# A change to a kernel

A Trainium2 kernel in raw Bass. Each change is traced through the code before it is run; then its result is given, and at the end why.

## The inputs

From the reference program:

~~~python
D_MODEL = 2048
BATCH = 1
SEQ = 512
DEPTH = 1
DEC_BATCH = 8
DEC_SEQ = 4
PAST_LEN = 2048
PAGE_SIZE = 128
N_HEADS = 8
N_KV_HEADS = 4
Q_PER_KV = N_HEADS // N_KV_HEADS
HEAD_DIM = 64
ROT_DIM = HEAD_DIM // 4
ROPE_THETA = 500000.0
Q_BLOCK = 128
ATT_WIDTH = N_HEADS * 2 * HEAD_DIM
KV_WIDTH = N_KV_HEADS * 2 * HEAD_DIM
LRU_WIDTH = 1024
LRU_BLOCKS = 8
LRU_BLOCK_W = LRU_WIDTH // LRU_BLOCKS
CONV_W = 4
LRU_C = 8.0
N_KEYS = 128
N_EXPERTS = N_KEYS * N_KEYS
PEER_HEADS = 8
PEER_TOPK = 16
PEER_KEY_DIM = 256
PEER_HALF = PEER_KEY_DIM // 2
PEER_POS_BLOCK = 128
RMS_EPS = 1e-6
OFF_Q = ATT_WIDTH
OFF_K = OFF_Q + KV_WIDTH
OFF_V = OFF_K + KV_WIDTH
OFF_L = OFF_V + LRU_WIDTH
OFF_GA = OFF_L + D_MODEL
IN_WIDTH = OFF_GA + D_MODEL
kernel_name = 'hybrid_diffattn_rglru_peer_step'
F32 = jnp.float32
~~~

The reference program's inputs, by name, type and shape:

~~~text
x_prompt: float32 [1, 512, 2048]
x_sample: float32 [8, 4, 2048]
cache_k: float32 [1, 160, 128, 4, 128]
cache_v: float32 [1, 160, 128, 4, 128]
state_conv: float32 [1, 8, 3, 1024]
state_h: float32 [1, 8, 1024]
page_table: int32 [8, 16]
norm1_g: float32 [1, 2048]
w_in: float32 [1, 2048, 7168]
lambda_q1: float32 [1, 64]
lambda_k1: float32 [1, 64]
lambda_q2: float32 [1, 64]
lambda_k2: float32 [1, 64]
subln_g: float32 [1, 128]
conv_w: float32 [1, 4, 1024]
conv_b: float32 [1, 1024]
lru_wa: float32 [1, 8, 128, 128]
lru_ba: float32 [1, 1024]
lru_wx: float32 [1, 8, 128, 128]
lru_bx: float32 [1, 1024]
lru_lambda: float32 [1, 1024]
w_att_up: float32 [1, 1024, 2048]
w_lru_up: float32 [1, 1024, 2048]
w_out: float32 [1, 2048, 2048]
norm2_g: float32 [1, 2048]
peer_wq: float32 [1, 2048, 2048]
peer_k1: float32 [1, 128, 128]
peer_k2: float32 [1, 128, 128]
peer_u: float32 [1, 16384, 2048]
peer_v: float32 [1, 16384, 2048]
final_g: float32 [2048]
~~~

## The kernel

This version passes the check below. Parts that the changes do not touch are left out, as marked.

~~~python
from contextlib import ExitStack, contextmanager
import numpy as np
import concourse.bass as bass
from concourse import mybir
F32 = mybir.dt.float32
I32 = mybir.dt.int32
U32 = mybir.dt.uint32
ALU = mybir.AluOpType
ACT = mybir.ActivationFunctionType
AX = mybir.AxisListType
P = 128
D = 2048
DC = D // P
SEQ, NB, NT = 512, 8, 4
TB = SEQ // P
NS = NB * NT
# ... lines 17 to 20 left out
LW, LB = 1024, 8
CW = 4
PAST, PAGE = 2048, 128
NK, PH, TOPK = 128, 8, 16
# ... lines 25 to 28 left out
HC = 256
COL_Q, COL_K, COL_V, COL_L, COL_GA, COL_GL = 0, 1024, 1536, 2048, 3072, 5120
NEG = -1e30
C_ID, C_CAUSAL, C_NEW, C_COMB, C_CS, C_ISC, C_REP, C_IOTA, C_ONE, C_PAGE, C_SEL, C_TOK = (
    0, 128, 256, 384, 448, 528, 530, 562, 690, 818, 819, 835)
C_END = 839
# ... lines 35 to 46 left out
    for tb in range(TB + 1):
# ... lines 48 to 62 left out
        self.eng, self.sem, self.n = eng, sem, 0
    def did(self, ins):
        ins.then_inc(self.sem, 1)
        self.n += 1
        return ins
    def settle(self):
        self.eng.wait_ge(self.sem, self.n)
TBS = [[0, 1], [2, 3, 4]]
GN = [256, 256 + NS]
# ... lines 72 to 82 stand in the diff
            return ctx.enter_context(nc.semaphore(name))
        AREA = 53100
        area = ctx.enter_context(nc.sbuf_tensor("area", [P, AREA], F32))
        PS = ctx.enter_context(nc.psum_tensor("PS", [P, 8, 512], F32))
        def at(off, words, spec=None, **dims):
            assert off + words <= AREA
            v = area[:, off:off + words]
            return v.rearrange(spec, **dims) if spec else v
        RING_AT, XN_AT, H0_AT, E0_AT = 0, 12288, 16384, 20480
        W_AT, X1_AT, L_AT, F_AT = 21312, 29504, 34112, 36416
        A_AT, KV_AT, K_AT = 44560, 46864, AREA - 1500
        assert K_AT == 51600
        ring = [at(RING_AT + s * D, D) for s in range(RING)]
        Xn = [at(XN_AT + s * D, D) for s in range(2)]
        h0 = at(H0_AT, 2 * D, "p (b n) -> p b n", b=2)
        h1 = at(X1_AT, 3 * D, "p (b n) -> p b n", b=3)
        eid0 = at(E0_AT, 256).bitcast(I32)
        gate0 = at(E0_AT + 256, 256)
        acts0 = at(E0_AT + 512, 256)
        W = at(W_AT, 8192, "p (s k n) -> p s k n", s=2, k=DC)
# ... lines 103 to 109 left out
        const = at(K_AT, C_END)
# ... lines 111 to 119 left out
        rstd = small(5)
# ... lines 121 to 125 left out
        stats = small(64)
        carry = small(LB * 4, "p (n c) -> p n c", n=LB)
# ... lines 128 to 135 left out
        steps_v = Steps(nc.vector, sem("vector_steps"))
        out_done = sem("out_done")
        outs = [0]
        def store(eng, dst, src):
            eng.dma_start(dst, src).then_inc(out_done, 16)
            outs[0] += 1
        w_in = io["w_in"][0].rearrange("(k p) n -> p k n", p=P)
# ... lines 143 to 145 left out
        w_q = io["peer_wq"][0].rearrange("(k p) n -> p k n", p=P)
# ... lines 147 to 152 left out
        def load_w(sp_, a, src):
            sp_.dma_start(W[:, a], src).then_inc(s_w[a], 16)
            loads[a] += 1
        def wait_w(pe, a):
            taken[a] += 1
            pe.wait_ge(s_w[a], 16 * taken[a])
# ... lines 159 to 167 stand in the diff
        for c in range(N_COLS):
            earlier = [e for e in range(c) if SLOT[e] == SLOT[c]]
            NTH.append(len(earlier) + 1)
            LAST.append(earlier[-1] if earlier else None)
        def end_of(table, tb):
            return max(c for c in range(N_COLS) if COLS[c][:2] == (table, tb)) + 1
        def slot_col(tile0, tile1, tb, j):
            tile, first = (tile0, tb * P) if tb < 2 else (tile1, (tb - 2) * P)
            return tile[:, first + j:first + j + 1]
        def fetch_rows(g_, upto):
            for c in range(fetched[0], min(upto, N_COLS)):
# ... lines 179 to 184 stand in the diff
                fetched[0] = c + 1
        def use_rows(v, upto):
            for c in range(used[0], upto):
                table, tb, j = COLS[c]
                row, act = ring[SLOT[c]], slot_col(acts0, acts1, tb, j)
                v.wait_ge(s_row[SLOT[c]], 16 * NTH[c])
                if table == 0:
                    v.tensor_tensor_reduce(row, row, Xn[(0, 1, 0, 1, 0)[tb]], 1.0, 0.0, ALU.mult, ALU.add,
                                           act).then_inc(s_used, 1)
                else:
                    dst = (h0[:, 0], None, None, h1[:, 1], Xn[1])[tb]
                    if c:
                        v.wait_ge(s_used, c)
                    v.scalar_tensor_tensor(dst, row, act, dst, ALU.mult, ALU.add).then_inc(s_used, 1)
                used[0] = c + 1
        def use_some(v, n):
            use_rows(v, used[0] + n)
        def act_cols(tile0, tile1, tb):
            n = P if tb < TB else NS
            tile, first = (tile0, tb * P) if tb < 2 else (tile1, (tb - 2) * P)
            return tile[:, first:first + n]
        gelus = [0]
        def gelu(act, tb):
            act.wait_ge(s_used, end_of(0, tb))
            a = act_cols(acts0, acts1, tb)
            act.activation(a, a, ACT.Gelu).then_inc(s_gelu, 1)
        def coefs(v, tb):
            gelus[0] += 1
            v.wait_ge(s_gelu, gelus[0])
            a = act_cols(acts0, acts1, tb)
            steps_v.did(v.tensor_tensor(a, a, act_cols(gate0, gate1, tb), ALU.mult))
            steps_v.settle()
# ... lines 217 to 287 left out
        def xnT_part(tb, d):
            g, first = (0, tb * P) if tb < 2 else (1, (tb - 2) * P)
# ... lines 290 to 292 left out
        with block_() as block:
# ... lines 294 to 305 left out
            def _(act):
# ... lines 307 to 316 left out
                act.activation(lam2, stats[:, 0:2], ACT.Exp).then_inc(s_lame, 1)
# ... lines 318 to 349 left out
        s_xc, s_gate, s_sig, s_la = sem("xc_ready"), sem("gates_psum"), sem("gates"), sem("log_a")
# ... lines 351 to 355 left out
        s_S, s_nb, s_p, s_dg = sem("scores"), sem("neg_max"), sem("exp"), sem("diagonals")
# ... lines 357 to 367 left out
        s_xr, s_o, s_hadd = sem("x_again"), sem("out_tile"), sem("h_tile")
# ... lines 369 to 375 stand in the diff
        xlP = at(41024, LB * 259, "p (n t) -> p n t", n=LB)
# ... lines 377 to 434 left out
        def stage1(g, columns):
            n_, tbs, nb, q0 = GN[g], TBS[g], NBG[g], 8 * NB0[g]
# ... lines 437 to 590 left out
        last = at(W_AT + 3840, LB * 36, "p (n c) -> p n c", n=LB)
# ... lines 592 to 710 left out
                    def scores(it):
                        h, qb = its[it]
                        if it >= 3:
                            pe.wait_ge(s_p, b0 + it - 2)
                        for c in range(2):
                            ins = pe.matmul(PS[:, c + 2 * (it % 3), 0:(qb + 1) * P], qT[g][64 * c:64 * c + 64, h, q_cols(qb)],
                                            kT[64 * c:64 * c + 64, h // 2, 0:(qb + 1) * P], start=True, stop=True)
                        ins.then_inc(s_S, 1)
# ... lines 719 to 961 left out
        def stage5(g, columns):
# ... lines 963 to 968 left out
            with block_() as block:
# ... lines 970 to 1029 left out
                def _(v):
# ... lines 1031 to 1043 left out
                    for i in range(NCH):
                        use_some(v, columns)
                        for x in range(2):
                            b = 2 * (i % 2) + x
                            dst = mT[g][:, 2 * i + x, :]
                            v.wait_ge(s_up, 16 * g + 2 * i + x + 1)
                            v.tensor_tensor(dst, sga[:, b, 0:n_], PS[:, b, 0:n_], ALU.mult).then_inc(s_mA, 1)
                            steps_v.did(v.tensor_tensor(sgl[:, b, 0:n_], sgl[:, b, 0:n_], PS[:, 4 + b, 0:n_], ALU.mult))
                            steps_v.settle()
                            v.tensor_tensor(dst, dst, sgl[:, b, 0:n_], ALU.add).then_inc(s_mB, 1)
        def stage6(g, columns):
            tbs, nb, o0 = TBS[g], NBG[g], 8 * NB0[g]
            h = (h0, h1)[g]
            with block_() as block:
# ... lines 1058 to 1088 left out
                def _(v):
# ... lines 1090 to 1092 left out
                    for c in range(NCH):
                        use_some(v, columns)
                        for i, tb in enumerate(tbs):
                            k = c * nb + i
# ... lines 1097 to 1104 stand in the diff
        def stage7(g, columns):
            tbs = TBS[g]
            h = (h0, h1)[g]
# ... lines 1108 to 1111 left out
            with block_() as block:
                @block.sync
                def _(sp_):
                    for a in range(2):
                        sp_.dma_start(kk[:, a, :], io[f"peer_k{a + 1}"][0]).then_inc(s_kk, 16)
                @block.scalar
                def _(act):
                    squares(act)
                    act.wait_ge(s_kkt, g + 1)
                    act.activation(kkT, PS[:, 4, 0:2 * NK].rearrange("p (a n) -> p a n", a=2), ACT.Copy).then_inc(s_kke, 1)
# ... lines 1122 to 1138 left out
                def _(pe):
                    pe.wait_ge(s_kk, 32 * (g + 1))
                    for a in range(2):
                        ins = pe.transpose(PS[:, 4, a * NK:(a + 1) * NK], kk[:, a, :], ident)
                    ins.then_inc(s_kkt, 1)
# ... lines 1144 to 1153 stand in the diff
            S2 = room(nb * 2 * NK, "p (b u n) -> p b u n", b=nb, u=2)
            cand = room(nb * SUMS, "p (b m) -> p b m", b=nb)
            cand2 = room(nb * SUMS, "p (b m) -> p b m", b=nb)
# ... lines 1157 to 1163 left out
            selp = room(32 * nb, "p (a m) -> p a m", a=2).bitcast(U32)
            selpf = room(32 * nb, "p (a m) -> p a m", a=2)
            pick = room(32 * nb, "p (a m) -> p a m", a=2)
# ... lines 1167 to 1178 stand in the diff
            with block_() as block:
                @block.sync
# ... lines 1181 to 1214 stand in the diff
                        if c:
                            scores(c - 1)
                @block.scalar
                def _(act):
# ... lines 1219 to 1240 stand in the diff
                        for i, u in tiles:
                            did(v.max_index(idx[:, i, u, 0:8], vals[:, i, u, 0:8], ks[i][:, u]))
# ... lines 1243 to 1249 stand in the diff
                        for i, u in tiles:
                            did(v.max_index(idx[:, i, u, 8:16], vals[:, i, u, 8:16], S2[:, i, u, :]))
# ... lines 1252 to 1271 left out
                        v.tensor_tensor(rel, best, best[:, :, 0:1].broadcast_to([P, nb, 16]), ALU.subtract).then_inc(s_rel, 1)
# ... lines 1273 to 1283 left out
                        for u in range(2):
# ... lines 1285 to 1289 left out
                            did(v.tensor_tensor(picked.rearrange("p (b k) i -> p b k i", b=nb),
                                                eq.rearrange("p (b k) i -> p b k i", b=nb),
                                                idxf[:, :, u, :].unsqueeze(2).broadcast_to([P, nb, 16, 16]), ALU.mult))
                            settle()
                            did(v.tensor_reduce(pick[:, u, :], picked, AX.X, ALU.add))
# ... lines 1295 to 1332 stand in the diff
        cut = at(49568, 2 * P, "p (a n) -> p a n", a=2).bitcast(U32)
# ... lines 1334 to 1346 stand in the diff
            order = [0, 1, 2, 4, 3]
# ... lines 1348 to 1353 stand in the diff
                if tb == 4:
                    act.wait_ge(s_sum, 1)
                    src = PS[0:np_, 0:4, :].rearrange("p a n -> p (a n)")
                else:
                    if tb in DENSE:
                        act.wait_ge(s_summed, 4)
                    else:
                        act.wait_ge(s_used, end_of(1, tb))
                    src = own(tb)
                if n:
                    act.wait_ge(s_root2, n)
                act.activation(junk2[0:np_], src, ACT.Square, accum_out=fsq[0:np_, tb:tb + 1]).then_inc(s_ysq, 1)
                act.wait_ge(s_ysq, n + 1)
                act.activation(frs[0:np_, tb:tb + 1], fsq[0:np_, tb:tb + 1], ACT.Sqrt, bias=eps[0:np_],
                               scale=1.0 / D).then_inc(s_root2, 1)
            with block_() as block:
                @block.sync
# ... lines 1371 to 1387 stand in the diff
                        store(sp_, yp[tb] if tb < TB else io["y_sample"].rearrange("b t d -> (b t) d"), own(tb))
                    sp_.wait_ge(out_done, 16 * outs[0])
                @block.gpsimd
                def _(g_):
# ... lines 1392 to 1397 stand in the diff
                            ins = act.activation(lists[:, a, P * b:P * (b + 1)], PS[:, 4, a * P:(a + 1) * P],
                                                 ACT.Copy, scale=scale)
                        ins.then_inc(s_lists, 1)
                        act.wait_ge(s_lists, b + 1)
                    def differences(k, t):
                        if k >= 2:
                            act.wait_ge(s_spread, k - 1)
# ... lines 1405 to 1411 left out
                    def keep(k, t):
                        act.wait_ge(s_spread, k + 1)
# ... lines 1414 to 1417 left out
                        ins.then_inc(s_kept, 1)
                    def build(half, blocks):
                        todo = batches(half, blocks)
# ... lines 1421 to 1426 left out
                    def take_sums(half):
                        act.wait_ge(s_chunk, NH1 * (half + 1))
# ... lines 1429 to 1441 stand in the diff
                    gelu(act, 4)
                    take_sums(1)
                    for n in range(5):
# ... lines 1445 to 1450 stand in the diff
                            pe.transpose(PS[:, 4, a * P:(a + 1) * P], cutf[:, a, :], ident)
                        pe.transpose(PS[:, 4, 2 * P:3 * P], act_cols(acts0, acts1, DENSE[b]), ident).then_inc(s_cutT, 1)
                    def build(half, blocks):
                        for k, t in batches(half, blocks):
                            pe.wait_ge(s_hot2, k + 1)
                            pe.wait_ge(s_hot1, k + 1)
                            if k >= 4:
                                pe.wait_ge(s_kept, k - 3)
# ... lines 1459 to 1461 left out
                            ins.then_inc(s_spread, 1)
                    def products(half):
                        pe.wait_ge(s_kept, 64 * (half + 1))
# ... lines 1465 to 1467 left out
                        for i in range(NH1):
                            n = NH1 * half + i
                            pe.wait_ge(s_vin[n % 3], 16 * (n // 3 + 1))
                            for b in range(2):
                                for q in range(4):
# ... lines 1473 to 1478 stand in the diff
                    build(0, [1])
# ... lines 1480 to 1486 left out
                    pe.wait_ge(s_used, end_of(1, 4))
                    for n in range(4):
                        ins = pe.matmul(PS[0:NS, n, :], const[:, C_REP:C_REP + NS], Xn[1][:, 512 * n:512 * (n + 1)],
                                        start=False, stop=True)
                    ins.then_inc(s_sum, 1)
# ... lines 1492 to 1501 stand in the diff
                        if k >= 2:
                            v.wait_ge(s_spread, k - 1)
                        at1 = iota[:, NH1 * half:NH1 * (half + 1)].unsqueeze(1).broadcast_to([P, 4, NH1])
                        did(v.tensor_tensor(hot1[:, k % 2], at1, lists[:, 0, t:t + 4].unsqueeze(2).broadcast_to([P, 4, NH1]),
                                            ALU.is_equal))
                        settle()
                        v.tensor_tensor(hot1[:, k % 2], hot1[:, k % 2],
                                        lists[:, 2, t:t + 4].unsqueeze(2).broadcast_to([P, 4, NH1]), ALU.mult).then_inc(s_hot1, 1)
                    def finish(n):
# ... lines 1511 to 1515 left out
                        src = own(tb) if tb < TB else PS[0:np_, 0:4, :].rearrange("p a n -> p (a n)")
                        v.scalar_tensor_tensor(own(tb), src, frs[0:np_, tb:tb + 1], fgb[0:np_],
# ... lines 1518 to 1559 stand in the diff
                    for n in range(4):
# ... lines 1561 to 1563 left out
        for g in range(2):
# ... lines 1565 to 1568 left out
                stage4(14, 6)
# ... lines 1570 to 1576 stand in the diff
        'lru_wx', 'lru_bx', 'lru_lambda', 'w_att_up', 'w_lru_up', 'w_out', 'norm2_g', 'peer_wq', 'peer_k1',
        'peer_k2', 'peer_u', 'peer_v', 'final_g']
# ... lines 1579 to 1581 left out
def kernel(**inputs):
# ... lines 1583 to 1585 left out
    arrays, io = {}, {}
    for name in _INS + ['const']:
        a = np.ascontiguousarray(inputs[name]) if name != 'const' else shape_constants()
        arrays[f"in_{name}_dram"] = a
        io[name] = nc.dram_tensor(f"in_{name}_dram", a.shape, mybir.dt.from_np(a.dtype), kind="ExternalInput").ap()
    for name, shape in _OUTS.items():
        io[name] = nc.dram_tensor(f"out_{name}_dram", shape, F32, kind="ExternalOutput").ap()
# ... lines 1593 to 1595 left out
~~~

## The check

Each version is built for the chip and then run in the instruction-level simulator with its race detector on. The run must end, and the outputs must be finite and agree with the reference within bounds. A version can fail by a data race, a semaphore race, a deadlock, NaN or inf, wrong values, a read of memory that it has not written, or a refusal by the build. The simulator fills memory that was never written with NaN and refuses most reads of bytes that still belong to an earlier tile.

## Change 1, to the kernel above

~~~diff
--- before.py
+++ after.py
@@ -72,11 +72,11 @@
 NBG = [2, 3]
 NB0 = [0, 2]
 RING, RING2 = 6, 5
-SEGS = ((0, 0, 0, 128), (0, 1, 0, 128), (1, 0, 0, 96), (0, 2, 0, 128), (1, 0, 96, 32), (0, 3, 0, 128),
-        (0, 4, 0, 32), (1, 4, 0, 32), (1, 3, 0, 128))
+SEGS = ((0, 0, 0, 128), (0, 1, 0, 128), (1, 0, 0, 128), (0, 2, 0, 128), (0, 3, 0, 128), (0, 4, 0, 32),
+        (1, 4, 0, 32), (1, 3, 0, 128))
 COLS = [(table, tb, j0 + j) for table, tb, j0, n in SEGS for j in range(n)]
 N_COLS = len(COLS)
-RING_END = 352
+RING_END = 384
 def build_trunk(nc, io):
     with ExitStack() as ctx:
         def sem(name):
@@ -159,9 +159,10 @@
         s_row = [sem(f"row_slot{s}_in") for s in range(RING)]
         s_used = sem("rows_used")
         s_gelu = sem("gelu")
-        eid1 = at(F_AT, GN[1]).bitcast(I32)
-        gate1 = at(F_AT + 288, GN[1])
-        acts1 = at(F_AT + 576, GN[1])
+        eid1 = at(44608, GN[1]).bitcast(I32)
+        gate1 = at(44608 + GN[1], GN[1])
+        acts1 = at(44608 + 2 * GN[1], GN[1])
+        s_route = sem("late_heads_routed")
         fetched, used = [0], [0]
         SLOT = [c % RING if c < RING_END else (c - RING_END) % RING2 for c in range(N_COLS)]
         NTH, LAST = [], []
@@ -179,6 +180,8 @@
                 table, tb, j = COLS[c]
                 if LAST[c] is not None:
                     g_.wait_ge(s_used, LAST[c] + 1)
+                if tb >= 2 and table == 0 and j % 16 == 0:
+                    g_.wait_ge(s_route, (0, PH, 2 * PH)[tb - 2] + j // 16 + 1)
                 g_.indirect_dma_start(ring[SLOT[c]], None, io[("peer_u", "peer_v")[table]][0],
                                       bass.IndirectOffsetOnAxis(ap=slot_col(eid0, eid1, tb, j), axis=0)
                                       ).then_inc(s_row[SLOT[c]], 16)
@@ -369,7 +372,7 @@
         s_kk, s_kkt, s_kke = sem("peer_keys_in"), sem("peer_keys_T"), sem("peer_keys_sbuf")
         s_qp, s_qpe = sem("query_tile"), sem("query_evac")
         s_ks, s_l1, s_rel, s_gexp = sem("key_scores"), sem("key_scores_read"), sem("gate_logits"), sem("gate_exp")
-        s_z4, s_g2 = sem("spare_rows_set"), sem("norm2_gain_in")
+        s_g2 = sem("norm2_gain_in")
         s_gf, s_eps, s_ysq, s_root2, s_y, s_sum = (sem("final_gain_in"), sem("eps_set"), sem("y_squares"),
                                                   sem("y_root"), sem("y_ready"), sem("samples_summed"))
         qk = at(F_AT, 3 * 1536, "p (b n) -> p b n", b=3)
@@ -1097,8 +1100,8 @@
                             v.wait_ge(s_o, o0 + k + 1)
                             dst = h[:rows(tb), i, HC * c:HC * (c + 1)]
                             v.tensor_tensor(dst, dst, PS[:rows(tb), k % 8, 0:HC], ALU.add).then_inc(s_hadd, 1)
-        kkT = at(45376, 2 * NK, "p (a n) -> p a n", a=2)
-        kk = at(45120, 2 * P, "p (a n) -> p a n", a=2)
+        kkT = at(46368, 2 * NK, "p (a n) -> p a n", a=2)
+        kk = at(46112, 2 * P, "p (a n) -> p a n", a=2)
         xsc = at(41024, 2 * D, "p (b n) -> p b n", b=2)
         gfb = at(41024, D)
         xn2T = mT
@@ -1144,10 +1147,9 @@
                     for i, tb in enumerate(tbs):
                         turn(pe, i, tb, xsc[:rows(tb), i % 2, :])
         SUMS = 8 * 16 + 8
-        def stage8(g):
-            tbs, nb, n_ = TBS[g], NBG[g], GN[g]
-            h = (h0, h1)[g]
-            at_ = [(0, KV_AT)[g]]
+        def stage8():
+            tbs, nb, n_ = TBS[0], NBG[0], GN[0]
+            at_ = [0]
             def room(words, spec=None, **dims):
                 at_[0] += words
                 return at(at_[0] - words, words, spec, **dims)
@@ -1167,12 +1169,8 @@
             rel = room(16 * nb, "p (b k) -> p b k", b=nb)
             gexp = room(16 * nb, "p (b k) -> p b k", b=nb)
             gsum = room(nb)
-            eidS = room(P).bitcast(I32)
-            gateS = room(P)
-            assert at_[0] <= (12288, K_AT)[g]
+            assert at_[0] <= 12288
             qc = at(43072, 2 * 2 * n_, "p (a u t) -> p a u t", a=2, u=2)
-            eidT = (eid0, room(256).bitcast(I32) if g else None)[g]
-            gateT = (gate0, room(256) if g else None)[g]
             def key_scores(c, i, u=slice(0, 2)):
                 bank = 4 + 2 * (c % 2) + i // 2
                 return PS[:, bank, (i % 2) * 2 * NK:(i % 2 + 1) * 2 * NK].rearrange("p (u n) -> p u n", u=2)[:, u]
@@ -1181,34 +1179,31 @@
                 def _(sp_):
                     sp_.dma_start(gfb, io["norm2_g"][0].partition_broadcast(P)).then_inc(s_g2, 16)
                     for c in range(2, PH):
-                        sp_.wait_ge(s_qp, 16 * g + 2 * (c - 1))
+                        sp_.wait_ge(s_qp, 2 * (c - 1))
                         load_w(sp_, c % 2, w_q[:, :, HC * c:HC * (c + 1)])
-                    if g == 0:
-                        for a in range(2):
-                            sp_.wait_ge(s_qp, 2 * (PH - 1 + a))
-                            load_w(sp_, a, w_in[:, :, COL_L + HC * a:COL_L + HC * (a + 1)])
+                    for a in range(2):
+                        sp_.wait_ge(s_qp, 2 * (PH - 1 + a))
+                        load_w(sp_, a, w_in[:, :, COL_L + HC * a:COL_L + HC * (a + 1)])
                 @block.tensor
                 def _(pe):
                     def queries(c):
                         wait_w(pe, c % 2)
                         for u in range(2):
                             if c >= 2:
-                                pe.wait_ge(s_qpe, 16 * g + 2 * (c - 2) + u + 1)
+                                pe.wait_ge(s_qpe, 2 * (c - 2) + u + 1)
                             for d in range(DC):
                                 ins = pe.matmul(PS[:, 2 * (c % 2) + u, 0:n_], W[:, c % 2, d, u * P:(u + 1) * P],
-                                                xn2T[g][:, d, :], start=d == 0, stop=d == DC - 1)
+                                                xn2T[0][:, d, :], start=d == 0, stop=d == DC - 1)
                             ins.then_inc(s_qp, 1)
                     def scores(c):
-                        pe.wait_ge(s_qpe, 16 * g + 2 * c + 2)
+                        pe.wait_ge(s_qpe, 2 * c + 2)
                         if c >= 2:
-                            pe.wait_ge(s_l1, 8 * g + c - 1)
+                            pe.wait_ge(s_l1, c - 1)
                         for i, tb in enumerate(tbs):
                             for u in range(2):
                                 ins = pe.matmul(key_scores(c, i, u)[0:rows(tb)], qc[:, c % 2, u, i * P:i * P + rows(tb)],
                                                 kkT[:, u, :], start=True, stop=True)
                         ins.then_inc(s_ks, 1)
-                    if g:
-                        pe.wait_ge(s_z4, 1)
                     for c in range(PH + 1):
                         if c < PH:
                             queries(c)
@@ -1219,22 +1214,18 @@
                     for c in range(PH + 1):
                         if c < PH:
                             for u in range(2):
-                                act.wait_ge(s_qp, 16 * g + 2 * c + u + 1)
+                                act.wait_ge(s_qp, 2 * c + u + 1)
                                 act.activation(qc[:, c % 2, u, :], PS[:, 2 * (c % 2) + u, 0:n_], ACT.Copy).then_inc(s_qpe, 1)
                         if c:
-                            act.wait_ge(s_rel, 8 * g + c)
+                            act.wait_ge(s_rel, c)
                             act.activation(gexp, rel, ACT.Exp).then_inc(s_gexp, 1)
                 @block.vector
                 def _(v):
                     did, settle = steps_v.did, steps_v.settle
                     tiles = [(i, u) for i in range(nb) for u in range(2)]
-                    if g:
-                        for c in range(2):
-                            ins = v.memset(key_scores(c, 2), 0.0)
-                        ins.then_inc(s_z4, 1)
                     for head in range(PH):
                         ks = [key_scores(head, i) for i in range(nb)]
-                        v.wait_ge(s_ks, 8 * g + head + 1)
+                        v.wait_ge(s_ks, head + 1)
                         for i, u in tiles:
                             did(v.max(vals[:, i, u, 0:8], ks[i][:, u]))
                         settle()
@@ -1243,7 +1234,7 @@
                         for i, u in tiles:
                             ins = v.match_replace(S2[:, i, u, :], vals[:, i, u, 0:8], ks[i][:, u], -3e38)
                         ins.then_inc(s_l1, 1)
-                        v.wait_ge(s_l1, 8 * g + head + 1)
+                        v.wait_ge(s_l1, head + 1)
                         for i, u in tiles:
                             did(v.max(vals[:, i, u, 8:16], S2[:, i, u, :]))
                         settle()
@@ -1295,38 +1286,23 @@
                         settle()
                         pk = pick.rearrange("p u (b k) -> p u b k", b=nb)
                         cols = slice(16 * head, 16 * head + 16)
-                        did(v.scalar_tensor_tensor(eidT.rearrange("p (b m) -> p b m", b=2)[:, :, cols],
+                        did(v.scalar_tensor_tensor(eid0.rearrange("p (b m) -> p b m", b=2)[:, :, cols],
                                                    pk[:, 0, 0:2], float(NK), pk[:, 1, 0:2], ALU.mult, ALU.add))
-                        if g:
-                            did(v.scalar_tensor_tensor(eidS[0:NS, cols], pk[0:NS, 0, 2], float(NK),
-                                                       pk[0:NS, 1, 2], ALU.mult, ALU.add))
-                        v.wait_ge(s_gexp, 8 * g + head + 1)
+                        v.wait_ge(s_gexp, head + 1)
                         did(v.tensor_reduce(gsum, gexp, AX.X, ALU.add))
                         settle()
                         did(v.reciprocal(gsum, gsum))
                         settle()
-                        did(v.tensor_tensor(gateT.rearrange("p (b m) -> p b m", b=2)[:, :, cols],
+                        did(v.tensor_tensor(gate0.rearrange("p (b m) -> p b m", b=2)[:, :, cols],
                                             gexp[:, 0:2], gsum[:, 0:2].unsqueeze(2).broadcast_to([P, 2, 16]), ALU.mult))
-                        if g:
-                            did(v.tensor_tensor(gateS[0:NS, cols], gexp[0:NS, 2],
-                                                gsum[0:NS, 2:3].broadcast_to([NS, 16]), ALU.mult))
-                        settle()
-                    if g:
-                        v.wait_ge(s_qp, 32)
-                        did(v.tensor_copy(eid1[:, 0:256], eidT))
-                        did(v.tensor_copy(gate1[:, 0:256], gateT))
-                        for q in range(4):
-                            for src, dst in ((eidS, eid1), (gateS, gate1)):
-                                did(v.tensor_copy(dst[NS * q:NS * (q + 1), 256:288], src[0:NS, NS * q:NS * (q + 1)]))
-                        settle()
-                    else:
-                        v.wait_ge(s_g2, 16)
-                        for b in range(2):
-                            did(v.scalar_tensor_tensor(Xn[b], h[:, b, :], rstd[:, b:b + 1], gfb, ALU.mult, ALU.mult))
-                        settle()
+                        settle()
+                    v.wait_ge(s_g2, 16)
+                    for b in range(2):
+                        did(v.scalar_tensor_tensor(Xn[b], h0[:, b, :], rstd[:, b:b + 1], gfb, ALU.mult, ALU.mult))
+                    settle()
         DENSE = (1, 2)
         NH1 = NK // 2
-        spread = [at(o, 32 * 256, "p (i t) -> p i t", i=32) for o in (W_AT, 37280)]
+        spread = [at(o, 32 * 256, "p (i t) -> p i t", i=32) for o in (W_AT, F_AT)]
         lists = at(35648, 3 * 256, "p (a t) -> p a t", a=3)
         hot2 = at(49568, 2 * 4 * NK, "p (b t n) -> p b t n", b=2, t=4)
         hot1 = at(50592, 2 * 4 * NH1, "p (b t n) -> p b t n", b=2, t=4)
@@ -1334,13 +1310,33 @@
         cutf = at(49568 + 2 * P, 2 * P, "p (a n) -> p a n", a=2)
         vrows = [at(o, D) for o in (45472, 47520, RING2 * D)]
         iota = const[:, C_IOTA:C_IOTA + NK]
-        fgb = at(43072, D)
+        fgb = Xn[0]
         junk2 = at(W_AT, D)
+        score3 = at(XN_AT + D, PH * 2 * NK, "p (c u n) -> p c u n", c=PH, u=2)
+        scoreS = [at(o, 2 * NK, "p (u n) -> p u n", u=2) for o in (K_AT + C_CAUSAL, 51104)]
+        prm_at = K_AT + C_END
+        left = at(E0_AT + 256, 2 * NK, "p (u n) -> p u n", u=2)
+        same = at(E0_AT + 256, 256, "p (m i) -> p m i", i=16)
+        picked1 = at(prm_at, 256, "p (m i) -> p m i", i=16)
+        best1 = at(prm_at + 256, 16)
+        sel1 = at(prm_at + 272, 16).bitcast(U32)
+        pick1 = at(prm_at + 288, 32, "p (a m) -> p a m", a=2)
+        cand1 = at(51360, SUMS)
+        vals1 = at(51360 + SUMS, 32, "p (u k) -> p u k", u=2)
+        idx1 = at(51392 + SUMS, 32, "p (u k) -> p u k", u=2).bitcast(U32)
+        idxf1 = at(51424 + SUMS, 32, "p (u k) -> p u k", u=2)
+        cand1b = at(K_AT + C_COMB, SUMS)
+        selp1 = stats[:, 0:32].rearrange("p (a m) -> p a m", a=2).bitcast(U32)
+        selpf1 = stats[:, 32:64].rearrange("p (a m) -> p a m", a=2)
+        gsum1 = carry.rearrange("p n c -> p (n c)")[:, 0:8]
+        qc1 = at(43072, 2 * 2 * GN[1], "p (a u t) -> p a u t", a=2, u=2)
         s_cut, s_cutT, s_lists = sem("list_parts"), sem("list_parts_T"), sem("lists_by_slot")
         s_diff, s_hot2, s_hot1 = sem("i2_differences"), sem("i2_one_hot"), sem("i1_coefficients")
-        s_spread, s_kept, s_xn = sem("spread_psum"), sem("spread_sbuf"), sem("g1_rows_normed")
+        s_spread, s_kept, s_xn = sem("spread_psum"), sem("spread_sbuf"), sem("third_block_rows")
         s_vin = [sem(f"v_chunk{n}_in") for n in range(3)]
         s_chunk, s_summed = sem("v_chunk_used"), sem("dense_sums_sbuf")
+        s_score3, s_g2s, s_g2b = sem("late_scores_sbuf"), sem("gain_for_samples"), sem("gain_for_block_3")
+        s_logits, s_exps = sem("late_gate_logits"), sem("late_gate_exp")
         def stage9():
             def own(tb):
                 return (h0[:, 0], h0[:, 1], h1[:, 0], h1[:, 1], h1[0:NS, 2])[tb]
@@ -1348,6 +1344,9 @@
             def batches(half, blocks):
                 first = 0 if half == 0 and blocks[0] == 0 else 32 if half == 0 else 64
                 return [(first + k, 128 * blocks[0] + 4 * k) for k in range(32 * len(blocks))]
+            def scores_at(c, i):
+                bank, first = 4 + 2 * (c % 2) + (i > 0), (i == 2) * 2 * NK
+                return PS[:, bank, first:first + 2 * NK].rearrange("p (u n) -> p u n", u=2)
             def root(act, n):
                 tb = order[n]
                 np_ = rows(tb)
@@ -1371,17 +1370,25 @@
                 def _(sp_):
                     def chunk(n):
                         sp_.dma_start(vrows[n % 3], io["peer_v"][0][NK * n:NK * (n + 1), :]).then_inc(s_vin[n % 3], 16)
+                    sp_.dma_start(gfb, io["norm2_g"][0].partition_broadcast(P)).then_inc(s_g2, 16)
+                    for c in range(2, PH):
+                        sp_.wait_ge(s_qp, 16 + 2 * (c - 1))
+                        load_w(sp_, c % 2, w_q[:, :, HC * c:HC * (c + 1)])
+                    sp_.wait_ge(s_ks, 2 * PH)
                     chunk(0)
                     chunk(1)
-                    sp_.wait_ge(s_used, RING_END - 4)
+                    sp_.wait_ge(s_used, RING_END)
                     chunk(2)
                     sp_.wait_ge(s_used, end_of(0, 2))
-                    sp_.dma_start(Xn[0][0:NS], io["norm2_g"][0].partition_broadcast(NS)).then_inc(s_g2, 16)
+                    sp_.dma_start(Xn[0][0:NS], io["norm2_g"][0].partition_broadcast(NS)).then_inc(s_g2s, 16)
+                    sp_.wait_ge(s_route, 2 * PH)
+                    sp_.dma_start(Xn[1], io["norm2_g"][0].partition_broadcast(P)).then_inc(s_g2b, 16)
                     for n in range(3, NK):
                         sp_.wait_ge(s_chunk, n - 2)
                         chunk(n)
-                    sp_.wait_ge(s_chunk, NK)
-                    sp_.dma_start(fgb, io["final_g"].partition_broadcast(P)).then_inc(s_gf, 16)
+                        if n == NK - 4:
+                            sp_.wait_ge(s_used, end_of(0, 4))
+                            sp_.dma_start(fgb, io["final_g"].partition_broadcast(P)).then_inc(s_gf, 16)
                     yp = io["y_prompt"][0].rearrange("(b p) d -> b p d", p=P)
                     for n, tb in enumerate(order):
                         sp_.wait_ge(s_y, n + 1)
@@ -1392,6 +1399,15 @@
                     fetch_rows(g_, N_COLS)
                 @block.scalar
                 def _(act):
+                    def keep_scores(c):
+                        act.wait_ge(s_ks, 8 + c + 1)
+                        q = slice(NS * (c % 4), NS * (c % 4 + 1))
+                        act.activation(score3[:, c], scores_at(c, 1), ACT.Copy)
+                        act.activation(scoreS[c // 4][q], scores_at(c, 2)[q], ACT.Copy).then_inc(s_score3, 1)
+                    def gate_exp(tb):
+                        act.wait_ge(s_logits, tb - 1)
+                        gates = act_cols(gate0, gate1, tb)
+                        act.activation(gates, gates, ACT.Exp).then_inc(s_exps, 1)
                     def by_slot(b):
                         act.wait_ge(s_cutT, b + 1)
                         for a, scale in ((0, 1.0), (1, -1.0), (2, 1.0)):
@@ -1429,13 +1445,23 @@
                         for b, dst in enumerate((h0[:, 1], h1[:, 0])):
                             act.activation(dst, PS[:, 4 * b:4 * b + 4, :].rearrange("p a n -> p (a n)"),
                                            ACT.Copy).then_inc(s_summed, 1)
+                    for c in range(PH + 1):
+                        if c < PH:
+                            for u in range(2):
+                                act.wait_ge(s_qp, 16 + 2 * c + u + 1)
+                                act.activation(qc1[:, c % 2, u, :], PS[:, 2 * (c % 2) + u, 0:GN[1]], ACT.Copy).then_inc(s_qpe, 1)
+                        if c:
+                            keep_scores(c - 1)
                     act.wait_ge(s_eps, 1)
                     act.wait_ge(s_xn, 1)
+                    gate_exp(2)
                     by_slot(0)
                     build(0, [0])
                     gelu(act, 2)
                     by_slot(1)
                     build(0, [1])
+                    gate_exp(3)
+                    gate_exp(4)
                     take_sums(0)
                     build(1, [0, 1])
                     gelu(act, 3)
@@ -1445,6 +1471,27 @@
                         root(act, n)
                 @block.tensor
                 def _(pe):
+                    def queries(c):
+                        wait_w(pe, c % 2)
+                        for u in range(2):
+                            if c >= 2:
+                                pe.wait_ge(s_qpe, 16 + 2 * (c - 2) + u + 1)
+                            for d in range(DC):
+                                ins = pe.matmul(PS[:, 2 * (c % 2) + u, 0:GN[1]], W[:, c % 2, d, u * P:(u + 1) * P],
+                                                xn2T[1][:, d, :], start=d == 0, stop=d == DC - 1)
+                            ins.then_inc(s_qp, 1)
+                    def scores(c):
+                        pe.wait_ge(s_qpe, 16 + 2 * c + 2)
+                        if c >= 2:
+                            pe.wait_ge(s_l1, 8 + c - 1)
+                            pe.wait_ge(s_score3, c - 1)
+                        q = slice(NS * (c % 4), NS * (c % 4 + 1))
+                        for u in range(2):
+                            pe.matmul(scores_at(c, 0)[:, u], qc1[:, c % 2, u, 0:P], kkT[:, u, :], start=True, stop=True)
+                            pe.matmul(scores_at(c, 1)[:, u], qc1[:, c % 2, u, P:2 * P], kkT[:, u, :], start=True, stop=True)
+                            ins = pe.matmul(scores_at(c, 2)[q, u], qc1[:, c % 2, u, 2 * P:GN[1]], kkT[:, u, :],
+                                            start=True, stop=True)
+                        ins.then_inc(s_ks, 1)
                     def turn_lists(b):
                         pe.wait_ge(s_cut, b + 1)
                         for a in range(2):
@@ -1473,6 +1520,13 @@
                                     ins = pe.matmul(PS[:, 4 * b + q, :], spread[i // 32][:, i % 32, P * b:P * (b + 1)],
                                                     vrows[n % 3][:, 512 * q:512 * (q + 1)], start=False, stop=i == NH1 - 1)
                             ins.then_inc(s_chunk, 1)
+                    for c in range(PH + 1):
+                        if c < PH:
+                            queries(c)
+                        if c:
+                            scores(c - 1)
+                    pe.wait_ge(s_l1, 2 * PH)
+                    pe.wait_ge(s_score3, PH)
                     turn_lists(0)
                     build(0, [0])
                     turn_lists(1)
@@ -1492,10 +1546,82 @@
                 @block.vector
                 def _(v):
                     did, settle = steps_v.did, steps_v.settle
+                    def top_keys(sc, from_psum):
+                        for u in range(2):
+                            did(v.max(vals1[:, u, 0:8], sc[:, u]))
+                        settle()
+                        for u in range(2):
+                            did(v.max_index(idx1[:, u, 0:8], vals1[:, u, 0:8], sc[:, u]))
+                        for u in range(2):
+                            ins = did(v.match_replace(left[:, u], vals1[:, u, 0:8], sc[:, u], -3e38))
+                        settle()
+                        for u in range(2):
+                            did(v.max(vals1[:, u, 8:16], left[:, u]))
+                        settle()
+                        for u in range(2):
+                            ins = v.max_index(idx1[:, u, 8:16], vals1[:, u, 8:16], left[:, u])
+                            if u == 1 and from_psum:
+                                ins.then_inc(s_l1, 1)
+                            else:
+                                did(ins)
+                    def best_pairs(logits):
+                        did(v.tensor_tensor(cand1[:, 0:P].rearrange("p (i j) -> p i j", i=8),
+                                            vals1[:, 0, 0:8].unsqueeze(2).broadcast_to([P, 8, 16]),
+                                            vals1[:, 1, :].unsqueeze(1).broadcast_to([P, 8, 16]), ALU.add))
+                        did(v.tensor_tensor(cand1[:, P:SUMS], vals1[:, 0, 8:16],
+                                            vals1[:, 1, 0:1].broadcast_to([P, 8]), ALU.add))
+                        settle()
+                        did(v.max(best1[:, 0:8], cand1))
+                        settle()
+                        did(v.max_index(sel1[:, 0:8], best1[:, 0:8], cand1))
+                        did(v.match_replace(cand1b, best1[:, 0:8], cand1, -3e38))
+                        settle()
+                        did(v.max(best1[:, 8:16], cand1b))
+                        settle()
+                        did(v.max_index(sel1[:, 8:16], best1[:, 8:16], cand1b))
+                        return v.tensor_tensor(logits, best1, best1[:, 0:1].broadcast_to([P, 16]), ALU.subtract)
+                    def experts(dst):
+                        did(v.tensor_copy(idxf1, idx1))
+                        settle()
+                        did(v.tensor_scalar(selp1[:, 0, :], sel1, 4, None, ALU.logical_shift_right))
+                        did(v.tensor_scalar(selp1[:, 1, :], sel1, 15, None, ALU.bitwise_and))
+                        settle()
+                        did(v.tensor_copy(selpf1, selp1))
+                        settle()
+                        did(v.scalar_tensor_tensor(pick1[:, 0, :], selpf1[:, 0, :], 8.0, selpf1[:, 1, :], ALU.is_ge, ALU.mult))
+                        settle()
+                        did(v.tensor_tensor(selpf1[:, 0, :], selpf1[:, 0, :], pick1[:, 0, :], ALU.add))
+                        did(v.tensor_tensor(selpf1[:, 1, :], selpf1[:, 1, :], pick1[:, 0, :], ALU.subtract))
+                        for u in range(2):
+                            settle()
+                            did(v.tensor_tensor(same, selpf1[:, u, :].unsqueeze(2).broadcast_to([P, 16, 16]),
+                                                const[:, C_IOTA:C_IOTA + 16].unsqueeze(1).broadcast_to([P, 16, 16]),
+                                                ALU.is_equal))
+                            settle()
+                            did(v.tensor_tensor(picked1, same, idxf1[:, u, :].unsqueeze(1).broadcast_to([P, 16, 16]), ALU.mult))
+                            settle()
+                            did(v.tensor_reduce(pick1[:, u, :], picked1, AX.X, ALU.add))
+                        settle()
+                        v.scalar_tensor_tensor(dst, pick1[:, 0, :], float(NK), pick1[:, 1, :], ALU.mult, ALU.add).then_inc(s_route, 1)
+                    def logits_done(ins, last):
+                        if last:
+                            ins.then_inc(s_logits, 1)
+                        else:
+                            did(ins)
+                    def gates_of(tb):
+                        v.wait_ge(s_exps, tb - 1)
+                        gates = act_cols(gate0, gate1, tb).rearrange("p (h k) -> p h k", k=16)
+                        nh = gates.shape[1]
+                        did(v.tensor_reduce(gsum1[:, 0:nh], gates, AX.X, ALU.add))
+                        settle()
+                        did(v.reciprocal(gsum1[:, 0:nh], gsum1[:, 0:nh]))
+                        settle()
+                        did(v.tensor_tensor(gates, gates, gsum1[:, 0:nh].unsqueeze(2).broadcast_to([P, nh, 16]), ALU.mult))
+                        settle()
                     def cut_list(b):
-                        experts = (eid0[:, P:2 * P], eid1[:, 0:P])[b].bitcast(U32)
-                        did(v.tensor_scalar(cut[:, 0, :], experts, 7, None, ALU.logical_shift_right))
-                        did(v.tensor_scalar(cut[:, 1, :], experts, NK - 1, None, ALU.bitwise_and))
+                        experts_ = (eid0[:, P:2 * P], eid1[:, 0:P])[b].bitcast(U32)
+                        did(v.tensor_scalar(cut[:, 0, :], experts_, 7, None, ALU.logical_shift_right))
+                        did(v.tensor_scalar(cut[:, 1, :], experts_, NK - 1, None, ALU.bitwise_and))
                         settle()
                         v.tensor_copy(cutf, cut).then_inc(s_cut, 1)
                     def coefficients(half, k, t):
@@ -1518,42 +1644,65 @@
                                                ALU.mult, ALU.mult).then_inc(s_y, 1)
                     v.memset(eps, EPS).then_inc(s_eps, 1)
                     v.wait_ge(s_g2, 32)
-                    for b in range(2):
-                        ins = v.scalar_tensor_tensor(Xn[b], h1[:, b, :], rstd[:, 2 + b:3 + b], gfb, ALU.mult, ALU.mult)
-                    ins.then_inc(s_xn, 1)
+                    v.scalar_tensor_tensor(Xn[0], h1[:, 0, :], rstd[:, 2:3], gfb, ALU.mult, ALU.mult).then_inc(s_xn, 1)
+                    v.wait_ge(s_xn, 1)
+                    for head in range(PH):
+                        v.wait_ge(s_ks, 8 + head + 1)
+                        top_keys(scores_at(head, 0), True)
+                        v.wait_ge(s_l1, 8 + head + 1)
+                        logits_done(best_pairs(gate1[:, 16 * head:16 * head + 16]), head == PH - 1)
+                        experts(eid1[:, 16 * head:16 * head + 16])
+                        use_rows(v, min(used[0] + 5, end_of(1, 0)))
                     cut_list(0)
-                    v.wait_ge(s_xn, 1)
-                    use_rows(v, RING_END)
+                    use_rows(v, end_of(1, 0))
                     v.wait_ge(s_lists, 1)
                     for k, t in batches(0, [0]):
                         coefficients(0, k, t)
                         use_some(v, 4)
+                    gates_of(2)
                     coefs(v, 2)
                     v.wait_ge(s_spread, 32)
+                    v.wait_ge(s_route, PH)
                     cut_list(1)
-                    use_some(v, 2)
-                    v.wait_ge(s_lists, 2)
-                    for k, t in batches(0, [1]):
-                        coefficients(0, k, t)
-                        if k % 2:
-                            use_some(v, 1)
-                    use_rows(v, end_of(1, 0))
-                    v.wait_ge(s_g2, 48)
+                    todo = batches(0, [1])
+                    for head in range(PH):
+                        v.wait_ge(s_score3, PH)
+                        top_keys(score3[:, head], False)
+                        settle()
+                        if head == 0:
+                            v.wait_ge(s_lists, 2)
+                        coefficients(0, *todo[4 * head])
+                        logits_done(best_pairs(gate1[:, P + 16 * head:P + 16 * head + 16]), head == PH - 1)
+                        coefficients(0, *todo[4 * head + 1])
+                        coefficients(0, *todo[4 * head + 2])
+                        experts(eid1[:, P + 16 * head:P + 16 * head + 16])
+                        coefficients(0, *todo[4 * head + 3])
+                    v.wait_ge(s_g2s, 16)
                     did(v.scalar_tensor_tensor(Xn[0][0:NS], h1[0:NS, 2, :], rstd[0:NS, 4:5], Xn[0][0:NS], ALU.mult, ALU.mult))
+                    v.wait_ge(s_g2b, 16)
+                    did(v.scalar_tensor_tensor(Xn[1], h1[:, 1, :], rstd[:, 3:4], Xn[1], ALU.mult, ALU.mult))
                     settle()
                     for q in range(1, 4):
                         did(v.tensor_copy(Xn[0][NS * q:NS * (q + 1)], Xn[0][0:NS]))
                     settle()
-                    use_some(v, 96)
+                    for r in range(2):
+                        use_some(v, 40)
+                        top_keys(scoreS[r], False)
+                        settle()
+                        logits_done(best_pairs(gate1[:, 256 + 16 * r:256 + 16 * r + 16]), r == 1)
+                        experts(eid1[:, 256 + 16 * r:256 + 16 * r + 16])
+                    use_some(v, 28)
                     for k, t in batches(1, [0, 1]):
                         coefficients(1, k, t)
-                        use_some(v, 1)
+                        if k % 5 < 4:
+                            use_some(v, 1)
                     use_rows(v, end_of(0, 4))
                     v.wait_ge(s_used, end_of(0, 3))
                     did(v.memset(Xn[1], 0.0))
                     settle()
-                    coefs(v, 3)
-                    coefs(v, 4)
+                    for tb in (3, 4):
+                        gates_of(tb)
+                        coefs(v, tb)
                     use_rows(v, end_of(1, 4))
                     use_some(v, 104)
                     v.wait_ge(s_gf, 16)
@@ -1570,7 +1719,8 @@
             stage5(g, 14 if g else 0)
             stage6(g, 7 if g else 0)
             stage7(g, 8 if g else 0)
-            stage8(g)
+            if g == 0:
+                stage8()
         stage9()
 _INS = ['x_prompt', 'x_sample', 'cache_k', 'cache_v', 'state_conv', 'state_h', 'page_table', 'norm1_g', 'w_in',
         'lambda_q1', 'lambda_k1', 'lambda_q2', 'lambda_k2', 'subln_g', 'conv_w', 'conv_b', 'lru_wa', 'lru_ba',
~~~

### Trace

1. Hunks in order.
- `SEGS`, `RING_END = 384`: columns (0,0) 0-127, (0,1) 128-255, (1,0) 256-383, (0,2) 384-511, (0,3) 512-639, (0,4) 640-671, (1,4) 672-703, (1,3) 704-831.
- `eid1/gate1/acts1` move to words 44608..45472; new `s_route`, waited in `fetch_rows`.
- `s_z4` removed; `kk` 46112, `kkT` 46368..46624.
- `stage8` for g = 0 only; its g = 1 `gfb` load, W loads and memsets go.
- `spread[1]` at `F_AT` (36416..44608); `fgb = Xn[0]`; scratch `score3`, `scoreS`, `left`, `same`, `cand1`, `vals1` and others; five new semaphores.
- stage9: queries and scores for group 1 on PE (banks 0-3, 4-7), copies on ACT, routing on DVE, new DMAs on SP.

2. Space. `cand1` 51360..51496, `vals1` ..51528, `idx1` ..51560, `idxf1` ..51592, under `K_AT` 51600. `scoreS[1]` 51104..51360 follows `hot1` (50592+512). `prm_at` = 52439, last use ends 52759 ≤ 53100. `cand1b` 51984..52120 covers `C_COMB` and `C_CS`, stopping short of `C_ISC` at 52128; `scoreS[0]` 51728..51984 covers `C_CAUSAL`, `C_NEW`; `C_REP`, `C_IOTA` stay intact. The readers of the covered constants are left out.

3. Does `kkT` die under `vrows[0]` (45472..47520)? `sp_.wait_ge(s_ks, 2 * PH)` precedes `chunk(0)`; `s_ks` reaches 16 on the last matmul of scores(7). `qc1` 43072..44224 lies in `spread[1]`, written by `keep` only after `s_spread`, which PE raises after `pe.wait_ge(s_score3, PH)`. `gfb` (41024..43072) is read by the `Xn[0]` product before the DVE coefficients that every build needs. All three close on those waits.

4. Semaphore bases. stage8 leaves `s_qp`, `s_qpe` at 16, `s_ks`, `s_l1` at 8, `s_g2` at 16. New waits: load c=2 at `s_qp` 18 (queries(0) done), c=7 at 28; ACT c=0,u=0 at 17; scores(7) at `s_qpe` 32, `s_l1` 14, `s_score3` 6; `s_g2` 32 after the one new load. Each matches a single incrementer. `s_g2s` and `s_g2b` are separate, each waited at 16.

5. `s_route`. Block 2 gives 1..8, block 3 gives 9..16, samples 17, 18. Fetch waits: column 384 needs 1, 496 needs 8, 512 needs 9, 624 needs 16, 640 needs 17, 656 needs 18. In the block 3 loop DVE uses no rows, so the fetch stall at 517 (`LAST` 512) blocks nothing. Then `use_some(v, 40)` twice gives 552, 592; +28 gives 620; 64 batches k = 64..127 with `k % 5 < 4` give 51 more, 671; `use_rows` reaches 672. Column 640 is used after both sample rounds. No cycle here.

6. `coefs(v, 2)` needs `s_used` 512: the first-build loop uses 32×4 = 128 from 384, exactly 512. ACT order `gate_exp(2)` (`s_logits` 1, raised at head 7), `by_slot(0)`, build, `gelu(2)` agrees with DVE. `gate_exp(4)` needs `s_logits` 3, which needs `s_g2s`, `s_g2b`; SP issues them after `s_used` 512 and `s_route` 16, before the chunk loop. `take_sums(0)` follows, and DVE's wait at k=66 on `s_spread` 65 is met once ACT passes it. The chain is acyclic on the printed lines.

7. Ring slots. `chunk(2)` writes slot 5 after `s_used` 384; the last slot-5 column is 383 (383 % 6 = 5). Closed. `used` on entry depends on omitted stage calls; `min(..., end_of(1, 0))` caps it at 384.

8. Does `left`/`same` (the bytes of `gate0`) clobber gates still needed? `coefs` for block 0 must have run before table-1 column 256; in the old code these columns were also consumed earlier. The `coefs(v, 0)`, `coefs(v, 1)` calls are in lines left out. `gelus` counting 3, 4, 5 in stage9 in order implies both precede stage9.

9. PSUM banks during scores. For c even: bank 4 holds i=0, bank 5 holds i=1 (0:256) and i=2 (256:512); odd c uses 6, 7. Of the scores, DVE reads only bank 4 or 6, ACT only 5 or 7, PE queries write 0-3. Reuse at c+2 waits `s_l1` and `s_score3`. `s_l1` rides on a `max_index` issued after the settle that covers all PSUM reads. ACT's first copy has no increment; the PSUM page of the Trainium skill ("PSUM — Partial Sum Buffer") calls the ScalarE queue strict FIFO, and the later write is held by the second copy's increment on the same bank. All matmuls use K = 128 from partition 0, so no two row tiles meet in a bank. Each score matmul is `start=True`, clearing bits only.

10. Sample matmul partitions. `scores_at(c, 2)[q, u]` starts at 0, 32, 64, 96 for c % 4 = 0..3, with M = 32. The Trainium skill, "TensorE: Matmul & The Clock Gate", lists column starts 0/32/64/96 taken from the output's start partition and reports a 4×4 packing measured; it also notes a quadrant-3 bug in the `xbus_sel` table, a field it places on LDW/MM for trn1. Start 96 is therefore legal as stated, though new to this kernel. All 128 partitions of `scoreS[0]`, `scoreS[1]` are written by c = 0..3 and 4..7, so no NaN enters `top_keys`. Layout: partition 32q+t, columns 256+16r hold head 4r+q, consistent with `Xn[0]` replicated in four quadrants and `gates_of(4)` with nh = 2.

11. Same-engine hazards on DVE. In `top_keys`, `max` → settle → `max_index`, `match_replace` → settle → `max` → settle. In head h+1 the first `max` writes `vals1[:, u, 0:8]`, last read in `best_pairs` before settles. `experts` begins with `tensor_copy(idxf1, idx1)`: `idx1[1, 8:16]` is covered by the `s_l1` wait or `settle()`. `sel1[:, 8:16]` is covered by the settle after the copy. The last instruction reads `pick1` with `s_route` only; the next write to `pick1` comes many settled instructions later on the in-order queue, a write after read. `match_replace` of head h+1 writes `left` over `same`, read before a settle. `cut_list(1)` waits `s_route` 8 before reading `eid1`. `gates_of` waits `s_exps`, which follows `s_logits` from the last logits write; earlier ones were settled.

12. `Xn` reuse. `score3` is `Xn[1]`: earlier readers were columns 128-255, in prior blocks. The gain DMA into `Xn[1]` waits `s_route` 16, after head 7 read `score3[:, 7]`. `Xn[0]` is written at stage9 start; columns 256-383 write `h0[:, 0]`, not `Xn`. `fgb` into `Xn[0]` waits `s_used` 672, the last table-0 read, and sits at n = 124, long after DVE can reach 672 without `s_chunk` 122. `v.wait_ge(s_gf, 16)` guards the read.

13. W. The first two `w_q` loads for g = 1 come from omitted lines; `taken` and `loads` counts continue unchanged. `spread[0]` over W is written after scores finish. `gsum1` in `carry` and `selp1` in `stats` reuse tiles of earlier blocks.

14. Weighing. No certain fault shows in the printed lines. The riskiest new accesses are the matmul output at partition 96 (step 10), the gain DMA over `score3`, closed by `sp_.wait_ge(s_route, 2 * PH)`, and `chunk(0)` over `kkT`, closed by `sp_.wait_ge(s_ks, 2 * PH)`. Remaining risk lies in the increment-less instruction (step 9), the write after read (step 11) and omitted lines. The version is expected to pass.

Verdict before the run: it passes the check (chance of passing: 62 in 100).

### Result

The version passed the check. It also gave the right result on a Trainium2 chip.

## Why change 1 passed

A near version failed with a data race:

~~~text
PsumBankConflict: PSUM bank conflict (core 0): Activation READ(PS) and the earlier DVE READ(PS) both use PSUM bank 4, partitions 0-31, and nothing orders them: the earlier instruction is DVE instruction #1925 and engine Activation is only synchronized with DVE instructions through #1921.
Prior Instruction I-18334 : DVE Max out=[dt.float32@area_set+51512:[[53100, 128], [1, 8]]] in=[dt.float32@PS_set+2176:[[4096, 128], [1, 128]]]  update:S[vector_steps]++1
Current Instruction I-14518 : ACT Activation wait:S[key_scores]>=9 out=[dt.float32@area_set+14336:[[53100, 128], [1, 256]]] in=[dt.float32@PS_set+2304:[[4096, 128], [1, 256]], 0, 1, 0] func=ActivationFunctionType.Copy 
~~~

From that version to this one:

~~~diff
--- before.py
+++ after.py
@@ -1346,6 +1346,6 @@
                 return [(first + k, 128 * blocks[0] + 4 * k) for k in range(32 * len(blocks))]
             def scores_at(c, i):
-                bank = 4 + 2 * (c % 2) + i // 2
-                return PS[:, bank, (i % 2) * 2 * NK:(i % 2 + 1) * 2 * NK].rearrange("p (u n) -> p u n", u=2)
+                bank, first = 4 + 2 * (c % 2) + (i > 0), (i == 2) * 2 * NK
+                return PS[:, bank, first:first + 2 * NK].rearrange("p (u n) -> p u n", u=2)
             def root(act, n):
                 tb = order[n]
~~~

The easiest place to break was the new score phase of stage9. Once `s_ks` reaches 9, DVE runs `top_keys(scores_at(head, 0), True)` and ACT runs `keep_scores`, and each waits only on PE, not on the other.

The deciding rule is in the Trainium skill, "PSUM — Partial Sum Buffer": two engines on one bank and quadrant collide, reads against reads and disjoint columns included. The message states the same rule.

The line that keeps it right is `bank, first = 4 + 2 * (c % 2) + (i > 0), (i == 2) * 2 * NK`. It gives i = 0, read by DVE, bank 4 or 6, and gives i = 1 and 2, read by ACT, bank 5 or 7.

The near version had `i // 2`, which puts i = 0 and i = 1 in one bank. Its message fits c = 0: DVE `Max` I-18334 reads `PS_set+2176` = 4×512 + 128, the u = 1 half of i = 0; ACT I-14518, waiting `key_scores>=9`, reads `PS_set+2304` = 4×512 + 256 and writes 14336 = `XN_AT + D`, which is `score3[:, 0]`.

`key_scores` in stage8 keeps `i // 2` safely: DVE is its only printed reader. The near version on a chip: not run.

The trace in hindsight. Step 9 decided it: "DVE reads only bank 4 or 6, ACT only 5 or 7" is the separation the near version lacked, though the closing step did not rank it among the riskiest accesses.

Steps 2, 7, 8 and 13 rested on left-out lines: the readers of the overwritten constants, `used` on entry, the earlier `coefs` calls, the first two `w_q` loads. Step 8's inference from `gelus` was a guess.

The pass settles those four, the increment-less instruction of step 9 and the write after read of step 11 for the race detector. The right result on the chip shows that the matmul output starting at partition 96 (step 10) worked in that run.

To carry over. When a change splits the reading of one matmul phase's PSUM output between ScalarE and VectorE, evaluate the bank formula for every index and check that the two engines share no bank and quadrant unless a wait orders them. A formula copied from a single-reader stage does not carry over without that check.
